# Spatial gating matmuls moved to split hi/lo operands with rescheduled gating steps, and a column-halved tail for the last FFN2 output tile

A Trainium2 kernel in raw Bass, reviewed for correctness before it was run.

## The reference

~~~python
import jax, jax.numpy as jnp
from jax import lax
import numpy as np
D_MODEL = 2048
BATCH = 1
SEQ = 256
DEPTH = 1
CHUNK = 64
N_MEM = 256
MIX_WIDTH = D_MODEL
W_A = MIX_WIDTH // 2
G_A = 8
GA_DIM = W_A // G_A
SGU_BLOCK = 128
W_B = MIX_WIDTH - W_A
H_B = 8
DH_B = W_B // H_B
Q_BLOCK = 128
X_HEADS = 4
X_DH = D_MODEL // X_HEADS
D_FF = 5632
EPS = 1e-6
kernel_name = "hybrid_sgu_stickbreak_macaron_block"
def rmsnorm(x, g):
    xf = x.astype(jnp.float32)
    y = xf * lax.rsqrt(jnp.mean(xf * xf, axis=-1, keepdims=True) + EPS)
    return (y * g.astype(jnp.float32)).astype(x.dtype)
def layernorm(x, g, b):
    xf = x.astype(jnp.float32)
    mu = jnp.mean(xf, axis=-1, keepdims=True)
    var = jnp.mean(jnp.square(xf - mu), axis=-1, keepdims=True)
    y = (xf - mu) * lax.rsqrt(var + EPS)
    return (y * g.astype(jnp.float32) + b.astype(jnp.float32)).astype(x.dtype)
def swiglu(x, w_in, w_out):
    gate, up = jnp.split(x @ w_in, 2, axis=-1)
    return (jax.nn.silu(gate) * up) @ w_out
def spatial_gating_unit(za, ln_g, ln_b, w_s, b_s):
    bsz, seq, _ = za.shape
    u, v = jnp.split(za, 2, axis=-1)
    v = layernorm(v.reshape(bsz, seq, G_A, GA_DIM),
                  ln_g.reshape(G_A, GA_DIM), ln_b.reshape(G_A, GA_DIM))
    v = v.reshape(bsz, seq // SGU_BLOCK, SGU_BLOCK, G_A, GA_DIM)
    cidx = jnp.arange(SGU_BLOCK) // CHUNK
    mask = cidx[None, :] <= cidx[:, None]
    w = jnp.where(mask[None], w_s, jnp.zeros((), w_s.dtype))
    mixed = jnp.einsum('gts,bnsgc->bntgc', w, v) + b_s.T[:, :, None]
    return u * mixed.reshape(bsz, seq, W_A)
def stick_breaking_attention(q, k, v):
    seq = q.shape[1]
    q = q * (DH_B ** -0.5)
    outs = []
    for i in range(seq // Q_BLOCK):
        end = (i + 1) * Q_BLOCK
        q_blk = q[:, i * Q_BLOCK:end]
        k_pre, v_pre = k[:, :end], v[:, :end]
        z = jnp.einsum('bqhd,bkhd->bhqk', q_blk, k_pre).astype(jnp.float32)
        t_pos = i * Q_BLOCK + jnp.arange(Q_BLOCK)
        s_pos = jnp.arange(end)
        causal = s_pos[None, :] < t_pos[:, None]
        log_beta = jax.nn.log_sigmoid(z)
        log_1m = jnp.where(causal, jax.nn.log_sigmoid(-z), 0.0)
        rest = lax.cumsum(log_1m, axis=3, reverse=True) - log_1m
        a = jnp.where(causal, jnp.exp(log_beta + rest), 0.0)
        outs.append(jnp.einsum('bhqk,bkhd->bqhd', a.astype(v.dtype), v_pre))
    return jnp.concatenate(outs, axis=1)
def memory_cross_attention(xn, memn, w_cq, w_ckv, w_co):
    bsz, seq, _ = xn.shape
    q = (xn @ w_cq).reshape(bsz, seq, X_HEADS, X_DH) * (X_DH ** -0.5)
    k, v = jnp.split(memn @ w_ckv, 2, axis=-1)
    k = k.reshape(bsz, N_MEM, X_HEADS, X_DH)
    v = v.reshape(bsz, N_MEM, X_HEADS, X_DH)
    s = jnp.einsum('bshd,bmhd->bhsm', q, k).astype(jnp.float32)
    p = jax.nn.softmax(s, axis=-1).astype(v.dtype)
    o = jnp.einsum('bhsm,bmhd->bshd', p, v).reshape(bsz, seq, D_MODEL)
    return o @ w_co
def setup_inputs(seed: int = 0) -> dict:
    key = jax.random.key(seed)
    ks = jax.random.split(key, 32)
    f32 = jnp.float32
    def w(k, shape, fan_in):
        return jax.random.normal(k, shape, f32) * (fan_in ** -0.5)
    def gain(k, shape):
        return 1.0 + 0.05 * jax.random.normal(k, shape, f32)
    L = DEPTH
    return {
        "x": jax.random.normal(ks[0], (BATCH, SEQ, D_MODEL), f32),
        "mem": jax.random.normal(ks[1], (BATCH, N_MEM, D_MODEL), f32),
        "ffn1_norm": gain(ks[2], (L, D_MODEL)),
        "ffn1_w_in": w(ks[3], (L, D_MODEL, 2 * D_FF), D_MODEL),
        "ffn1_w_out": w(ks[4], (L, D_FF, D_MODEL), D_FF),
        "mix_norm": gain(ks[5], (L, D_MODEL)),
        "w_mix_in": w(ks[6], (L, D_MODEL, 2 * W_A + 3 * W_B), D_MODEL),
        "ln_v_gain": gain(ks[7], (L, W_A)),
        "ln_v_bias": 0.02 * jax.random.normal(ks[8], (L, W_A), f32),
        "spatial_w": w(ks[9], (L, G_A, SGU_BLOCK, SGU_BLOCK), SGU_BLOCK),
        "spatial_b": 1.0 + 0.1 * jax.random.normal(ks[10], (L, G_A, SGU_BLOCK), f32),
        "gnorm_a": gain(ks[11], (L, W_A)),
        "gnorm_b": gain(ks[12], (L, W_B)),
        "w_mix_out": w(ks[13], (L, MIX_WIDTH, D_MODEL), MIX_WIDTH),
        "cross_norm": gain(ks[14], (L, D_MODEL)),
        "mem_norm": gain(ks[15], (L, D_MODEL)),
        "w_cq": w(ks[16], (L, D_MODEL, D_MODEL), D_MODEL),
        "w_ckv": w(ks[17], (L, D_MODEL, 2 * D_MODEL), D_MODEL),
        "w_co": w(ks[18], (L, D_MODEL, D_MODEL), D_MODEL),
        "ffn2_norm": gain(ks[19], (L, D_MODEL)),
        "ffn2_w_in": w(ks[20], (L, D_MODEL, 2 * D_FF), D_MODEL),
        "ffn2_w_out": w(ks[21], (L, D_FF, D_MODEL), D_FF),
        "final_norm": gain(ks[22], (D_MODEL,)),
    }
def reference(x, mem, ffn1_norm, ffn1_w_in, ffn1_w_out, mix_norm, w_mix_in,
              ln_v_gain, ln_v_bias, spatial_w, spatial_b, gnorm_a, gnorm_b,
              w_mix_out, cross_norm, mem_norm, w_cq, w_ckv, w_co,
              ffn2_norm, ffn2_w_in, ffn2_w_out, final_norm):
    bsz, seq, _ = x.shape
    h = x
    for l in range(DEPTH):
        h = h + 0.5 * swiglu(rmsnorm(h, ffn1_norm[l]), ffn1_w_in[l], ffn1_w_out[l])
        z = rmsnorm(h, mix_norm[l]) @ w_mix_in[l]
        za = jax.nn.gelu(z[..., :2 * W_A])
        q, k, v = jnp.split(z[..., 2 * W_A:], 3, axis=-1)
        y_a = spatial_gating_unit(za, ln_v_gain[l], ln_v_bias[l], spatial_w[l], spatial_b[l])
        y_b = stick_breaking_attention(q.reshape(bsz, seq, H_B, DH_B),
                                       k.reshape(bsz, seq, H_B, DH_B),
                                       v.reshape(bsz, seq, H_B, DH_B)).reshape(bsz, seq, W_B)
        y = jnp.concatenate([rmsnorm(y_a, gnorm_a[l]), rmsnorm(y_b, gnorm_b[l])], axis=-1)
        h = h + y @ w_mix_out[l]
        h = h + memory_cross_attention(rmsnorm(h, cross_norm[l]), rmsnorm(mem, mem_norm[l]),
                                       w_cq[l], w_ckv[l], w_co[l])
        h = h + 0.5 * swiglu(rmsnorm(h, ffn2_norm[l]), ffn2_w_in[l], ffn2_w_out[l])
    return rmsnorm(h, final_norm)
_drawn_inputs = setup_inputs
def setup_inputs(seed=0):
    import zlib
    import numpy as np
    out = dict(_drawn_inputs(seed))
    spreads = {}
    factors = {'ln_v_gain': 3.582,
     'ln_v_bias': 8.0,
     'cross_norm': 8.0,
     'mem_norm': 8.0,
     'ffn2_norm': 4.025}
    for name, (base, spread) in spreads.items():
        noise = np.random.default_rng([zlib.crc32(name.encode()), seed]).standard_normal(out[name].shape)
        drawn = base * np.exp(spread * noise) if base else spread * noise
        out[name] = __import__('jax').numpy.asarray(drawn.astype(out[name].dtype))
    for name, factor in factors.items():
        out[name] = (out[name] * factor).astype(out[name].dtype)
    return out
~~~

## The kernel before

This version passed the check below.

Parts that the change does not touch are left out, as marked.

~~~python
from contextlib import ExitStack
import concourse.bass as bass
from concourse import mybir
from concourse.alu_op_type import AluOpType as ALU
P = 128
D = 2048
TOK = 256
FF = 5632
W_GROUP = 1024
HEADS_B = 8
EPS = 1e-6
CH = 512
NT = TOK // P
UK = 2
RING = 4
DC = D // CH
KT = D // P
U8 = KT // UK
FKT = FF // P
U22 = FKT // UK
WARM = 8
FJ = FF // CH
OUT_SCALE = float(D) ** -0.5
FFN1_IN = 0
FFN1_OUT = FFN1_IN + 2 * FJ * U8
MIX_IN = FFN1_OUT + DC * U22
CKV = MIX_IN + 10 * U8
MIX_OUT = CKV + 2 * DC * U8
CQ = MIX_OUT + DC * U8
CO = CQ + DC * U8
FFN2_IN = CO + DC * U8
FFN2_OUT = FFN2_IN + 2 * FJ * U8
UNITS = FFN2_OUT + DC * U22
MIX_COLS = [1024, 1536, 0, 512, 2048, 3072, 2560, 3584, 4096, 4608]
CKV_COLS = [D + CH * c for c in range(DC)] + [CH * c for c in range(DC)]
FILLS = [("x", U8), ("hid1", FJ), ("h1", DC), ("ya0", 1), ("ya1", 1), ("yb0", 1), ("yb1", 1),
         ("h2", DC)] + [(f"cq{k}", 1) for k in range(DC)] + [("h3", DC), ("hid2", FJ)]
PE_FILLS = [("h2", 1)]
TURNS = [("hid1", FJ), ("h1", DC), ("qk", 4), ("ya0", 1), ("ya1", 1), ("ck0", 1), ("yb0", 1),
         ("ck1", 1), ("yb1", 1), ("ck2", 1), ("ck3", 1), ("h2", DC - 1)] + [(f"cq{k}", 1) for k in range(DC)] + [
         ("h3", DC), ("hid2", FJ)]
AUX = ["sgu0", "sgu1"]
# ... lines 43 to 45 left out
STATS = ["x", "h1", "ln0", "ln1", "mem", "ya", "yb", "h2", "h3", "out0", "out1"]
SQUARES = [("x", DC), ("h1", DC), ("mem", DC), ("ya", 2), ("yb", 2), ("h2", DC), ("h3", DC),
           ("out", DC - 1)]
GAIN_ROWS = [("ffn1_norm", 16), ("mix_norm", 16), ("gnorm_a", 8), ("gnorm_b", 8), ("cross_norm", 16),
             ("mem_norm", 16), ("ffn2_norm", 16), ("spatial_b", 8)]
GAIN_AT = {}
for _name, _rows in GAIN_ROWS:
    GAIN_AT[_name] = sum(r for _, r in GAIN_ROWS[:len(GAIN_AT)])
N_GAINS = sum(r for _, r in GAIN_ROWS)
STAGED = [("qk", 4), ("ck", DC), ("cq", DC)]
RESIDUAL = [("x", 1), ("h1", DC), ("h2", DC), ("h3", DC), ("out", DC)]
VALUES = [("bv", 2), ("cv", DC)]
# ... lines 58 to 63 left out
    raise KeyError(name)
def split_number(name, k=0):
    return number(FILLS, name, k)
Y_FILLS = ["ya0", "ya1", "yb0", "yb1"]
Y_AT = [(0, 4), (1, 4), (6, 4), (7, 4)]
MEM_AT = [(1, 6), (3, 2), (4, 2), (5, 0)]
H3_AT = [(2, 7), (3, 1), (4, 1)]
Y_GAINS = [GAIN_AT["gnorm_a"], GAIN_AT["gnorm_a"] + 4, GAIN_AT["gnorm_b"], GAIN_AT["gnorm_b"] + 4]
FIRST_PAIR = ([(side, u) for u in range(5) for side in range(2)] + [(0, u) for u in range(5, U8)]
              + [(1, u) for u in range(5, U8)])
X_AT = [FIRST_PAIR.index((0, u)) for u in range(U8)]
HALVED = 3
HEAD_PAIR = ([(0, u) for u in range(U8 - 2)] + [(1, u) for u in range(5)] + [(0, u) for u in range(U8 - 2, U8)]
             + [(1, u) for u in range(5, U8)])
HEAD_END = HEAD_PAIR.index((0, U8 - 1)) + 1
OUT_DVE = [slice(0, 256), slice(256, 2 * CH), slice(3 * CH, D)]
CO_PAIR = [(c, 2 * head + i) for heads in ((0, 1), (2,), (3,)) for c in range(2) for head in heads
           for i in range(2)]
def ring_distance(u, after_long):
    if u >= RING or not after_long:
        return RING
    return U22 % RING if u < U22 % RING else U22 % RING + RING
def slot_loads(base, slot):
    n, at = 0, 0
    while at < base:
        length = U22 if FFN1_OUT <= at < MIX_IN or at >= FFN2_OUT else U8
        n += len(range(slot, length, RING))
        at += length
    return n
def encoder_block(nc, x, x_cols, mem, mem_cols, first_cols, ws_cols, ffn1_w_in, ffn1_w_out, w_mix_in,
                  ln_v_gain, ln_v_bias, w_mix_out, w_cq, w_ckv, w_co, ffn2_w_in, ffn2_w_out,
# ... lines 95 to 97 left out
    ACT = mybir.ActivationFunctionType
    AX = mybir.AxisListType.X
    ctx = ExitStack()
    with ctx:
        def sb(name, shape, dt=f32, scope=ctx):
            return scope.enter_context(nc.sbuf_tensor(name, shape, dt))
        def sem(name):
            return ctx.enter_context(nc.semaphore(name))
# ... lines 106 to 133 left out
        tri = sb("tri", [P, P])
        ones = sb("ones", [P, P])
        later = sb("later", [P, P])
        tri_r = sb("tri_r", [P, P], f32r)
        ones_r = sb("ones_r", [P, P], f32r)
        with ExitStack() as region:
            x_t = sb("x_t", [P, KT, TOK], f32, region)
        with ExitStack() as region:
            mem_t = sb("mem_t", [P, KT, TOK], f32, region)
        with ExitStack() as region:
            hid_hi = sb("hid_hi", [P, FKT - KT, TOK], f32r, region)
            hid_lo = sb("hid_lo", [P, FKT - KT, TOK], f32r, region)
        with ExitStack() as region:
            qk_t = sb("qk_t", [P, 2 * HEADS_B, TOK], f32, region)
            uv = sb("uv", [P, NT, 2 * W_GROUP], f32, region)
            with ExitStack() as inner:
                vb = sb("vb", [P, NT, W_GROUP], f32, inner)
                z = sb("z", [P, 2, 384], f32, inner)
                sp = sb("sp", [P, 2, 384], f32, inner)
                ex = sb("ex", [P, 2, 384], f32, inner)
                sp_lo = sb("sp_lo", [P, 2, 384], f32r, inner)
                with ExitStack() as early:
                    ws_t = sb("ws_t", [P, 8, P], f32, early)
                with ExitStack() as late:
                    sp_hi = sb("sp_hi", [P, 2, 384], f32r, late)
            with ExitStack() as inner:
                q_hi = sb("q_hi", [P, 4, TOK], f32r, inner)
                q_lo = sb("q_lo", [P, 4, TOK], f32r, inner)
                prob = sb("prob", [P, NT, TOK], f32, inner)
                p_hi = sb("p_hi", [P, NT, TOK], f32r, inner)
                p_lo = sb("p_lo", [P, NT, TOK], f32r, inner)
# ... lines 165 to 168 left out
        bounce = nc.dram_tensor("bounce", (sum(n for _, n in TURNS), TOK, CH), f32, kind="Internal").ap()
# ... lines 170 to 175 left out
        acc = ctx.enter_context(nc.psum_tensor("acc", [P, 2 * NT, CH], f32))
        tp = ctx.enter_context(nc.psum_tensor("tp", [P, 4, TOK], f32))
        aux = ctx.enter_context(nc.psum_tensor("aux", [P, 2, CH], f32))
# ... lines 179 to 206 left out
        ones_set = sem("ones_set")
        consts = sem("consts")
        silu_done = sem("silu_done")
        hid_done = sem("hid_done")
        staged = sem("staged")
        gelu_done = sem("gelu_done")
        val_done = sem("val_done")
        res_done = sem("res_done")
        sq_done = sem("sq_done")
        half_squared = sem("half_squared")
        stat_in = sem("stat_in")
        stat_out = sem("stat_out")
        v_norm = sem("v_norm")
        v_affine = sem("v_affine")
        ws_done = sem("ws_done")
        ya_done = sem("ya_done")
        qk_done = sem("qk_done")
        z_done = sem("z_done")
        log_done = sem("log_done")
        sp_masked = sem("sp_masked")
        sums_ready = sem("sums_ready")
        sp_hi_done = sem("sp_hi_done")
        sp_lo_done = sem("sp_lo_done")
        ex_done = sem("ex_done")
        exp_done = sem("exp_done")
        ex_masked = sem("ex_masked")
        yb_done = sem("yb_done")
        nmax_done = sem("nmax_done")
        prob_exp = sem("prob_exp")
        prob_done = sem("prob_done")
        k_hi_done = sem("k_hi_done")
# ... lines 238 to 258 left out
        def _(eng):
            def load(w, index, first, u, after_long=False, wait=True):
                if wait:
                    eng.wait_ge(w_lo_done, first + (u - ring_distance(u, after_long) + 1))
                elif u < HALVED:
                    eng.dma_start(raw[:, u, 0], w[u, :, 0:CH]).then_inc(first_w_in[u], 16)
                    eng.dma_start(raw[:, u, 1], w[u, :, CH:2 * CH]).then_inc(w_loaded[u], 16)
                    return
                eng.dma_start(raw[:, u % RING].rearrange("p k n -> p (k n)"),
                              w[bass.ds(index, 1)].rearrange("a p n -> p (a n)")
                              ).then_inc(w_loaded[u % RING], 16)
            def send(turn, src, ready, count):
                eng.wait_ge(ready, count)
                eng.dma_start(bounce[bass.ds(turn, 1)].rearrange("a (t p) n -> p (a t) n", p=P), src
                              ).then_inc(sent, 16)
            def fetch(turn, first=False):
                eng.wait_ge(sent, 16 * turn + 16)
                if not first:
                    eng.wait_ge(turned, turn)
                for q in range(4):
                    eng.dma_start(xs[32 * q:32 * q + 32],
                                  bounce[bass.ds(turn, 1), :, q * P:(q + 1) * P].rearrange(
                                      "a (b j) n -> j (a b) n", j=32)).then_inc(fetched, 16)
            def chunk(w, index, base, after_long=False, late=None, early=None, first=False, last=None,
                      before=None):
                for u in range(U8):
# ... lines 285 to 304 left out
            def ffn_in(w, base, hid, late=None, last=None):
                if base == FFN1_IN:
                    for p in range(2 * U8):
                        if p and p in X_AT:
                            load_x_t(X_AT.index(p))
                        load(w, p, base, p, wait=p >= RING)
                        if 6 <= p < 6 + DC:
                            load_x(p - 6)
# ... lines 313 to 468 left out
        def _(eng):
# ... lines 470 to 566 left out
            eng.wait_ge(ones_set, 1)
            eng.activation(nmax[:, 0:1], ones[:, 0:1], ACT.Copy).then_inc(act_self, 1)
            steps[0] += 1
            def first_pair_of_x(silu):
                for p in range(2 * U8):
                    if p == 0:
                        eng.wait_ge(first_w_in[0], 16)
                        eng.activation(w_hi[:, 0, 0], raw[:, 0, 0], ACT.Copy).then_inc(first_hi, 1)
                        eng.wait_ge(gains_in, 16)
                        eng.wait_ge(x_t_in[0], 16)
                        eng.activation(a_hi[:, 1], x_t[:, 1], ACT.Copy, scale=gains[:, 1:2]).then_inc(t_hi, 1)
                        eng.wait_ge(w_loaded[0], 16)
                        eng.activation(w_hi[:, 0, 1], raw[:, 0, 1], ACT.Copy).then_inc(w_hi_done, 1)
                        continue
                    if p in X_AT:
                        x_hi(X_AT.index(p))
                    if p < HALVED:
                        eng.wait_ge(first_w_in[p], 16)
                        eng.activation(w_hi[:, p, 0], raw[:, p, 0], ACT.Copy).then_inc(first_hi, 1)
                        eng.wait_ge(w_loaded[p], 16)
                        eng.activation(w_hi[:, p, 1], raw[:, p, 1], ACT.Copy).then_inc(w_hi_done, 1)
                        continue
                    split(FFN1_IN, p // U8, p % U8, wait=p >= RING)
                    if 10 <= p < 10 + DC:
                        q = p - 10
# ... lines 592 to 596 left out
            def gelu(c, done):
                eng.wait_ge(w_used, done)
                for t in range(NT):
                    last = eng.activation(uv[:, t, MIX_COLS[c]:MIX_COLS[c] + CH], acc[:, NT * (c % 2) + t],
                                          ACT.Gelu_apprx_tanh, scale=rstd[:, stat("h1"), t:t + 1])
                last.then_inc(gelu_done, 1)
            for c in range(10):
                first = MIX_IN + U8 * c
                for u in range(U8):
                    split(MIX_IN, c, u, after_long=c == 0)
                    if u == 0 and c == 2:
                        eng.wait_ge(stat_out, stat("h1") + 1)
                        gelu(0, MIX_IN + HEAD_END)
                    if u == 1 and 2 <= c <= 5:
                        mem_part_hi(c - 2)
                    if u == 1 and 5 <= c <= 6:
                        eng.wait_ge(ya_done, c - 4)
                        squares("ya", c - 5, uv[:, :, (c - 5) * CH:(c - 4) * CH])
                    if u == 3 and 2 <= c <= 4:
                        gelu(c - 1, first)
                    if (c, u) in MEM_AT:
                        q = MEM_AT.index((c, u))
                        eng.wait_ge(mem_in, 16 * q + 16)
                        squares("mem", q, memq[:])
                    if u == 3 and 5 <= c <= 8:
                        to_stage(first - U8, (c - 1) % 2, "h1",
                                 sent, 16 * (number(TURNS, "qk", c - 6) + 1 if c > 5
                                             else number(TURNS, "h1", 3) + 1))
                    if u == 4 and c == 0:
                        residual_squares("h1", DC - 1)
                    if u == 2 and c == 1:
                        fill_hi(turned, number(TURNS, "h1", 3) + 1, a_hi[:, 3 * 4:4 * 4],
                                GAIN_AT["mix_norm"] + 3 * 4)
            for c in range(2 * DC):
                first = CKV + U8 * c
                for u in range(U8):
# ... lines 633 to 635 left out
                    if u == 0 and c == 0:
                        eng.activation(tri_r[:], tri[:], ACT.Copy).then_inc(sums_ready, 1)
                        eng.activation(ones_r[:], ones[:], ACT.Copy).then_inc(sums_ready, 1)
                    if u == 1 and 1 <= c <= 4:
                        eng.wait_ge(ex_done, c)
# ... lines 641 to 656 left out
                    if u == 6 and c < 4:
                        eng.wait_ge(sp_masked, c + 1)
                        eng.activation(sp_hi[:], sp[:], ACT.Copy).then_inc(sp_hi_done, 1)
                    if u == 5 and c == 4:
                        eng.wait_ge(yb_done, 4)
# ... lines 662 to 680 left out
            def keys_hi(head):
                eng.wait_ge(w_used, CQ)
                eng.wait_ge(turned, number(TURNS, f"ck{head}") + 1)
                eng.activation(k_hi(head), mem_k[:, 4 * head:4 * head + 4], ACT.Copy).then_inc(k_hi_done, 1)
            def values_hi(head):
                eng.wait_ge(w_used, CQ)
# ... lines 687 to 689 left out
            def queries_hi(head):
                if head:
                    eng.wait_ge(aux_full, AUX.index(f"s{head - 1}") + 1)
                fill_hi(turned, number(TURNS, f"cq{head}") + 1, q_hi[:])
            def prob_t_hi(head):
                eng.wait_ge(aux_full, AUX.index(f"pt{head}") + 1)
                eng.activation(p_hi[:], aux4[:, 2:4], ACT.Copy).then_inc(p_hi_done, 1)
            def head_out_hi(head):
                eng.wait_ge(aux_full, AUX.index(f"o{head}") + 1)
                eng.activation(a_hi[:, 4 * head:4 * head + 4], aux4, ACT.Copy).then_inc(o_hi, 1)
            for c in range(DC):
                for u in range(U8):
# ... lines 702 to 791 left out
        def _(eng):
# ... lines 793 to 883 left out
            def ffn_out(base, hidden, hid, name, hi, lo, gain):
# ... lines 885 to 895 left out
                with eng.Fori(1, DC) as n:
                    for u in range(U22):
                        split(u, base + U22 * n + u)
                        if u == 3:
                            eng.wait_ge(w_used, base + U22 * n)
                            if hi is not None:
                                eng.wait_ge(sent, 16 * number(TURNS, hid, FJ - 1) + 16 * n)
# ... lines 903 to 923 left out
            def first_pair_of_x():
                for p in range(2 * U8):
                    if p == 0:
                        eng.tensor_scalar(a_hi[:, 0], first_x, gains[:, 0:1], None, ALU.mult
                                          ).then_inc(first_x_hi, 1)
                        for k, src, ready in ((0, first_x, first_x_hi), (1, x_t[:, 1], t_hi)):
# ... lines 930 to 935 left out
                            eng.tensor_tensor(w_lo[:, 0, k], raw[:, 0, k], w_hi[:, 0, k].bitcast(f32),
                                              ALU.subtract).then_inc((first_lo, w_lo_done)[k], 1)
                        continue
                    if p in X_AT:
                        x_lo(X_AT.index(p))
                    if p < HALVED:
                        eng.wait_ge(first_hi, 1 + p)
                        eng.tensor_tensor(w_lo[:, p, 0], raw[:, p, 0], w_hi[:, p, 0].bitcast(f32),
                                          ALU.subtract).then_inc(first_lo, 1)
                        eng.wait_ge(w_hi_done, p + 1)
                        eng.tensor_tensor(w_lo[:, p, 1], raw[:, p, 1], w_hi[:, p, 1].bitcast(f32),
                                          ALU.subtract).then_inc(w_lo_done, 1)
                        continue
                    split(p, p)
# ... lines 950 to 952 left out
            ffn_out(FFN1_OUT, hidden, "hid1", "h1", a_hi, a_lo, GAIN_AT["mix_norm"])
            def normalise_v(half):
                v = uv[:, :, W_GROUP + half * CH:W_GROUP + (half + 1) * CH]
                k = stat(f"ln{half}")
                eng.wait_ge(gelu_done, half + 1)
                for t in range(NT):
                    for g in range(4):
# ... lines 960 to 964 left out
                eng.tensor_scalar(tot[:, k, 0:8], mv[:, :, 1], 1.0, EPS, ALU.mult, ALU.add
                                  ).then_inc(stat_in, 1)
            def apply_v(half):
                v = uv[:, :, W_GROUP + half * CH:W_GROUP + (half + 1) * CH]
                k = stat(f"ln{half}")
# ... lines 970 to 976 left out
                last.then_inc(v_norm, 1)
            def gate_half(half):
                eng.wait_ge(aux_full, AUX.index(f"sgu{half}") + 1)
                eng.wait_ge(gelu_done, 3 + half)
                for g in range(4):
                    u = uv[:, :, (4 * half + g) * P:(4 * half + g + 1) * P]
                    m = aux4[:, g].rearrange("p (t c) -> p t c", t=NT)
                    at = GAIN_AT["spatial_b"] + 4 * half + g
                    last = eng.scalar_tensor_tensor(out=u, in0=m, scalar=gains[:, at:at + 1], in1=u,
                                                    op0=ALU.add, op1=ALU.mult)
                chain(last)
                eng.sem_inc(ya_done, 1)
                eng.sem_inc(aux_read, 1)
            for c in range(10):
                first = MIX_IN + U8 * c
                for u in range(U8):
                    split(u, first + u)
                    if u == 6 and 2 <= c <= 3:
                        apply_v(c - 2)
                    if u == 1 and 2 <= c <= 5:
                        mem_part_lo(c - 2)
                    if u == 1 and c == 7:
                        eng.wait_ge(stat_out, stat("ya") + 1)
                        for t in range(NT):
                            y = uv[:, t, 0:W_GROUP]
                            last = eng.tensor_scalar(y, y, rstd[:, stat("ya"), t:t + 1], None, ALU.mult)
                        last.then_inc(ya_done, 1)
                    if u == 4 and c == 5:
                        mean_square("mem", DC, D)
                    if u == 2 and c == 6:
                        mean_square("ya", 2, W_GROUP)
                    if u == 3 and c == 0:
                        residual(MIX_IN, 1, DC - 1, 0.5)
                    if u == 3 and c == 9:
                        values(first, 0, "h1", vb[:, :, 0:CH])
                    if u in (2, 7) and c == 2:
                        normalise_v((2, 7).index(u))
                    if u == 5 and 4 <= c <= 5:
                        gate_half(c - 4)
                    if u == 6 and c == 0:
                        mean_square("h1", DC, D)
                    if u == 1 and c == 1:
                        turn_fill("h1", DC - 1, number(TURNS, "h1", DC - 1))
                    if u == 2 and c == 1:
                        fill_lo(split_number("h1", 3), a_lo[:, 12:16], a_hi[:, 12:16],
                                GAIN_AT["mix_norm"] + 12)
                    if u == 3 and c == 3:
                        eng.wait_ge(ws_in, 16)
                        eng.memset(ws_t[64:P, :, 0:64], 0.0).then_inc(ws_done, 1)
                    if u == 0 and 6 <= c <= 9:
                        at = (0, HEADS_B, 4, HEADS_B + 4)[c - 6]
                        turn(number(TURNS, "qk", c - 6), qk_t[:, at:at + 4])
            def masked_softplus(j):
                eng.wait_ge(log_done, j + 1)
# ... lines 1031 to 1039 left out
            for c in range(2 * DC):
                first = CKV + U8 * c
                for u in range(U8):
# ... lines 1043 to 1049 left out
                    if u == 1 and 1 <= c <= 4:
                        eng.wait_ge(aux_full, AUX.index(f"cum{c - 1}") + 1)
                        for b, cols in ((0, slice(0, TOK)), (1, slice(TOK, 384))):
                            n = cols.stop - cols.start
# ... lines 1054 to 1072 left out
                    if u == 3 and 1 <= c <= 4:
                        eng.wait_ge(aux_full, AUX.index(f"av{c - 1}") + 1)
                        mixed = aux[:, 0].rearrange("p (a t d) -> p a t d", a=2, t=NT)
                        for t in range(NT):
# ... lines 1077 to 1087 left out
                    if u == 5 and c < 4:
                        eng.wait_ge(aux_full, AUX.index(f"z{c}") + 1)
                        chain(eng.tensor_scalar(z[:], aux[:, :, 0:384], P ** -0.5, None, ALU.mult))
                        eng.sem_inc(z_done, 1)
# ... lines 1092 to 1227 left out
            def last_residual(t, cols):
                c = h[:, t, slice(D - CH + cols.start, D - CH + cols.stop)]
                eng.scalar_tensor_tensor(out=c, in0=acc[:, NT + t, cols], scalar=0.5, in1=c, op0=ALU.mult,
                                         op1=ALU.add).then_inc(last_done, 1)
            def last_mean(t, parts):
                eng.wait_ge(sq_done, number(SQUARES, "out", DC - 2) + 1)
                eng.wait_ge(eps_set, 1)
                eng.wait_ge(last_sq, t + 1)
                k = stat(f"out{t}")
                eng.tensor_reduce(out=tot[:, k, 0:1], in_=out_sq[:, t, 0:1 + parts], axis=AX, op=ALU.add
                                  ).then_inc(out_stat, 1)
            eng.wait_ge(last_ready, 1)
            last_residual(0, slice(0, CH))
            eng.wait_ge(last_done, 1)
            eng.tensor_tensor(stage[:, 0], h[:, 0, D - CH:D], final_gain[:, 0, D - CH:D], ALU.mult
                              ).then_inc(last_scaled, 1)
            last_mean(0, DC)
            eng.wait_ge(last_ready, 2)
            last_residual(1, slice(0, CH // 2))
            last_residual(1, slice(CH // 2, CH))
            eng.wait_ge(last_done, 3)
            half = h[:, 1, D - CH // 2:D]
            chain(eng.scalar_tensor_tensor(out=stage[:, 1, 0:CH // 2], in0=half, scalar=1.0 / D, in1=half,
                                           op0=ALU.mult, op1=ALU.mult, accum_out=out_sq[:, 1, DC + 1:DC + 2]))
            last_mean(1, DC + 1)
            eng.wait_ge(out_rstd, 2)
            for cols in OUT_DVE[:2]:
                eng.tensor_scalar(h[:, 1, cols], h[:, 1, cols], rstd[:, stat("out1"), 0:1], None, ALU.mult
                                  ).then_inc(out_dve, 1)
            cols = OUT_DVE[2]
            eng.scalar_tensor_tensor(out=h[:, 1, cols], in0=h[:, 1, cols], scalar=rstd[:, stat("out1"), 0:1],
                                     in1=final_gain[:, 0, cols], op0=ALU.mult, op1=ALU.mult
                                     ).then_inc(out_dve, 1)
        @block.tensor
        def _(eng):
            def products(unit, slot, k_of, acc_at, start, stop):
                eng.wait_ge(w_lo_done, unit + 1)
                for i in range(UK):
                    x_hi, x_lo = k_of(i)
# ... lines 1267 to 1295 left out
            def ffn_out(base, in_base, hi, lo, hid, name):
                def k_tile(k):
                    return (hi[:, k], lo[:, k]) if k < KT else (hid_hi[:, k - KT], hid_lo[:, k - KT])
                def unit(n, u, acc_at):
# ... lines 1300 to 1304 left out
                    if u == U22 - 2:
                        eng.wait_ge(t_read, number(FILLS, hid, FJ - 1) + 1)
                    unit(0, u, 0)
                with eng.Fori(1, DC if name != "out" else DC - 1) as n:
                    eng.wait_ge(res_done, number(RESIDUAL, name) - 1 + n)
                    for u in range(U22):
                        unit(n, u, n % 2)
                if name != "out":
                    return
                n = DC - 1
                eng.wait_ge(res_done, number(RESIDUAL, name) - 1 + n)
                for u in range(U22 - RING):
                    unit(n, u, n % 2)
                for t in range(NT):
                    rows = slice(t * P, (t + 1) * P)
                    for u in range(U22 - RING, U22):
                        eng.wait_ge(w_lo_done, base + U22 * n + u + 1)
                        for i in range(UK):
                            x_hi, x_lo = k_tile(UK * u + i)
                            dst = acc[:, NT * (n % 2) + t]
                            eng.matmul(dst, x_hi[:, rows], w_hi[:, u % RING, i], start=False, stop=False)
                            eng.matmul(dst, x_hi[:, rows], w_lo[:, u % RING, i], start=False, stop=False)
                            last = eng.matmul(dst, x_lo[:, rows], w_hi[:, u % RING, i], start=False,
                                              stop=u == U22 - 1 and i == UK - 1)
                    last.then_inc(last_ready, 1)
            def fill_h(name, res, n):
                eng.wait_ge(res_done, number(RESIDUAL, res, n) + 1)
                eng.wait_ge(t_read, number(FILLS, name, n))
                fill(lambda k, t: h[:, t, CH * n + k * P:CH * n + (k + 1) * P])
            eng.wait_ge(ones_set, 1)
            for _ in range(WARM):
                eng.matmul(aux[:, 0, 0:P], ones[:], ones[:], start=True, stop=True)
            eng.wait_ge(consts, 2)
            def by_part(p, tiles, x_hi_in, w_hi_in, x_lo_in, w_lo_in):
                side, u = FIRST_PAIR[p]
                def part(x, w, start=False):
                    for k in tiles:
                        for t in range(NT):
                            last = eng.matmul(acc[:, NT * side + t], x[:, k, t * P:(t + 1) * P],
                                              w[:, p % RING, k - UK * u], start=start and k == 0, stop=False)
# ... lines 1345 to 1352 left out
            def first_pair_of_x():
                by_part(0, [0], (first_x_hi, 1), (first_hi, 1), (first_lo, 1), (first_lo, 2))
                by_part(0, [1], (t_hi, 1), (w_hi_done, 1), (t_read, 1), (w_lo_done, 1)).then_inc(w_used, 1)
                for p in range(1, 2 * U8):
                    side, u = FIRST_PAIR[p]
# ... lines 1358 to 1363 left out
                    if p < 6:
                        by_part(p, [UK * u, UK * u + 1], (t_hi, u + 1), (w_hi_done, p + 1), (t_read, u + 1),
                                (w_lo_done, p + 1)).then_inc(w_used, 1)
                        continue
                    eng.wait_ge(t_read, number(FILLS, "x", u) + 1)
# ... lines 1369 to 1374 left out
                    if u == 0:
                        eng.wait_ge(res_done, number(RESIDUAL, name, 2 + c) + 1)
                    if u % 2 == 0 and c == 0:
                        eng.wait_ge(t_read, number(FILLS, name, u // 2) + 1)
                    products(base + pos, pos % RING, lambda i: (hi[:, UK * u + i], lo[:, UK * u + i]), c,
                             u == 0, u == U8 - 1)
            head_pair(MIX_IN, a_hi, a_lo, "h1")
            for c in range(2, 10):
                first = MIX_IN + U8 * c
                if 2 <= c <= 5:
                    eng.wait_ge(gelu_done, c - 1)
                if 6 <= c:
                    eng.wait_ge(staged, number(STAGED, "qk", c - 6) + 1)
                for u in range(U8):
                    unit_d(first, u, a_hi, a_lo, c % 2)
                    if u == 1 and 4 <= c <= 5:
                        half = c - 4
                        eng.wait_ge(v_affine, half + 1)
                        if half == 0:
                            eng.wait_ge(ws_done, 1)
                        else:
                            eng.wait_ge(aux_read, AUX.index("sgu1"))
                        for g in range(4):
                            at = W_GROUP + (4 * half + g) * P
                            last = eng.matmul(aux4[:, g].rearrange("p (t c) -> p t c", t=NT),
                                              ws_t[:, 4 * half + g], uv[:, :, at:at + P],
                                              start=True, stop=True)
                        last.then_inc(aux_full, 1)
            for c in range(2 * DC):
                first = CKV + U8 * c
                if c <= 5:
                    eng.wait_ge(val_done, c + 1)
                else:
                    eng.wait_ge(staged, number(STAGED, "ck", c - 6) + 1)
                for u in range(U8):
                    if c == 0 and u % 2 == 0:
                        eng.wait_ge(mem_lo, u // 2 + 1)
                    unit_d(first, u, b_hi, b_lo, c % 2)
                    if u == 1 and c < 4:
                        if c % 2 == 0:
                            eng.wait_ge(turned, number(TURNS, "qk", 3) + 1)
                        eng.wait_ge(aux_read, AUX.index(f"z{c}"))
                        for a in range(2):
                            q_t, k_t = qk_t[:, 2 * c + a], qk_t[:, HEADS_B + 2 * c + a]
                            eng.matmul(aux[:, a, 0:TOK], k_t[:, 0:P], q_t, start=True, stop=True)
                            last = eng.matmul(aux[:, a, TOK:384], k_t[:, P:TOK], q_t[:, P:TOK],
                                              start=True, stop=True)
                        last.then_inc(aux_full, 1)
                    if u == 5 and c < 4:
                        if c == 0:
                            eng.wait_ge(sums_ready, 2)
                        eng.wait_ge(sp_lo_done, c + 1)
                        eng.wait_ge(aux_read, AUX.index(f"cum{c}"))
                        front = aux[:, 0].rearrange("p (a n) -> p a n", a=2)
                        back = aux[:, 1, 0:TOK].rearrange("p (a n) -> p a n", a=2)
# ... lines 1430 to 1434 left out
                        eng.matmul(back, tri_r[:], sp_lo[:, :, TOK:384], start=False, stop=True
                                   ).then_inc(aux_full, 1)
                    if u == 7 and c < 4:
                        eng.wait_ge(ex_masked, c + 1)
                        eng.wait_ge(val_done, number(VALUES, "bv", 1) + 1)
                        eng.wait_ge(aux_read, AUX.index(f"av{c}"))
                        mixed = aux[:, 0].rearrange("p (a t d) -> p a t d", a=2, t=NT)
                        for a in range(2):
# ... lines 1443 to 1447 left out
                            last = eng.matmul(mixed[:, a, 1], ex[:, a, TOK:384], vb[:, 1, head],
                                              start=False, stop=True)
                        last.then_inc(aux_full, 1)
            for c in range(DC):
                first = MIX_OUT + U8 * c
# ... lines 1453 to 1460 left out
            def scores(head):
                eng.wait_ge(t_hi, split_number(f"cq{head}") + 1)
                eng.wait_ge(k_lo_done, head + 1)
                eng.wait_ge(aux_read, AUX.index(f"s{head}"))
                for t in range(NT):
                    rows = slice(t * P, (t + 1) * P)
# ... lines 1467 to 1471 left out
                    for k in range(4):
                        last = eng.matmul(aux4[:, t], q_lo[:, k, rows], k_hi(head)[:, k], start=False,
                                          stop=k == 3)
                last.then_inc(aux_full, 1)
            def transpose_probs(head):
                eng.wait_ge(prob_done, head + 1)
                for m in range(NT):
                    for t in range(NT):
                        last = eng.transpose(aux4[:, 2 + m, t * P:(t + 1) * P],
                                             prob[:, t, m * P:(m + 1) * P], ident[:])
                last.then_inc(aux_full, 1)
            def head_out(head):
                eng.wait_ge(aux_read, AUX.index(f"pt{head}"))
                eng.wait_ge(p_hi_done, head + 1)
                eng.wait_ge(v_lo_done, head + 1)
                for k in range(4):
# ... lines 1488 to 1491 left out
                    if k == 0:
                        eng.wait_ge(aux_read, AUX.index(f"o{head}"))
                    for m in range(NT):
                        last = eng.matmul(aux4[:, k], v_hi(head)[:, m, cols], p_lo[:, m], start=False,
                                          stop=m == NT - 1)
                last.then_inc(aux_full, 1)
            for c in range(DC):
                first = CQ + U8 * c
# ... lines 1500 to 1580 left out
def kernel(**inputs):
# ... lines 1582 to 1587 left out
    for name, a in lay_out(inputs).items():
        arrays["in_" + name] = a
        args.append(nc.dram_tensor("in_" + name, a.shape, mybir.dt.from_np(a.dtype),
                                   kind="ExternalInput").ap())
    out = nc.dram_tensor("out_h", (1, TOK, D), mybir.dt.float32, kind="ExternalOutput").ap()
# ... lines 1593 to 1596 left out
~~~

## The change

The spatial gating matmuls, until now plain fp32, become three f32r products (hi·hi, hi·lo, lo·hi). ScalarE makes the rounded halves and VectorE the remainders, in scratch that shares space with the later attention buffers, and gating, squares and scaling move a few units later to give those splits time. At the end of FFN2, the last three k-tiles of the second token tile are computed by column halves, with the second half's remainder going to the idle `aux` bank. VectorE can then start the final residual from `acc` while TensorE finishes, and add the `aux` part afterwards.

~~~diff
--- before.py
+++ after.py
@@ -75,8 +75,9 @@
 HALVED = 3
 HEAD_PAIR = ([(0, u) for u in range(U8 - 2)] + [(1, u) for u in range(5)] + [(0, u) for u in range(U8 - 2, U8)]
              + [(1, u) for u in range(5, U8)])
 HEAD_END = HEAD_PAIR.index((0, U8 - 1)) + 1
+LAST_HALVED = 3
 OUT_DVE = [slice(0, 256), slice(256, 2 * CH), slice(3 * CH, D)]
 CO_PAIR = [(c, 2 * head + i) for heads in ((0, 1), (2,), (3,)) for c in range(2) for head in heads
            for i in range(2)]
 def ring_distance(u, after_long):
@@ -145,8 +146,13 @@
             hid_lo = sb("hid_lo", [P, FKT - KT, TOK], f32r, region)
         with ExitStack() as region:
             qk_t = sb("qk_t", [P, 2 * HEADS_B, TOK], f32, region)
             uv = sb("uv", [P, NT, 2 * W_GROUP], f32, region)
+            with ExitStack() as inner:
+                ws_hi = sb("ws_hi", [P, 8, P], f32r, inner)
+                ws_lo = sb("ws_lo", [P, 8, P], f32r, inner)
+                gv_hi = sb("gv_hi", [P, NT, CH], f32r, inner)
+                gv_lo = sb("gv_lo", [P, NT, CH], f32r, inner)
             with ExitStack() as inner:
                 vb = sb("vb", [P, NT, W_GROUP], f32, inner)
                 z = sb("z", [P, 2, 384], f32, inner)
                 sp = sb("sp", [P, 2, 384], f32, inner)
@@ -218,8 +224,12 @@
         stat_out = sem("stat_out")
         v_norm = sem("v_norm")
         v_affine = sem("v_affine")
         ws_done = sem("ws_done")
+        ws_hi_done = sem("ws_hi_done")
+        ws_lo_done = sem("ws_lo_done")
+        gv_hi_done = sem("gv_hi_done")
+        gv_lo_done = sem("gv_lo_done")
         ya_done = sem("ya_done")
         qk_done = sem("qk_done")
         z_done = sem("z_done")
         log_done = sem("log_done")
@@ -608,9 +618,19 @@
                         eng.wait_ge(stat_out, stat("h1") + 1)
                         gelu(0, MIX_IN + HEAD_END)
                     if u == 1 and 2 <= c <= 5:
                         mem_part_hi(c - 2)
-                    if u == 1 and 5 <= c <= 6:
+                    if u == 0 and c == 4:
+                        eng.wait_ge(ws_done, 1)
+                        eng.activation(ws_hi[:], ws_t[:], ACT.Copy).then_inc(ws_hi_done, 1)
+                    if u == 4 and 4 <= c <= 5:
+                        half = c - 4
+                        eng.wait_ge(v_affine, half + 1)
+                        if half == 1:
+                            eng.wait_ge(aux_full, AUX.index("sgu0") + 1)
+                        at = W_GROUP + half * CH
+                        eng.activation(gv_hi[:], uv[:, :, at:at + CH], ACT.Copy).then_inc(gv_hi_done, 1)
+                    if u == 6 and 5 <= c <= 6:
                         eng.wait_ge(ya_done, c - 4)
                         squares("ya", c - 5, uv[:, :, (c - 5) * CH:(c - 4) * CH])
                     if u == 3 and 2 <= c <= 4:
                         gelu(c - 1, first)
@@ -994,26 +1014,36 @@
                     if u == 6 and 2 <= c <= 3:
                         apply_v(c - 2)
                     if u == 1 and 2 <= c <= 5:
                         mem_part_lo(c - 2)
-                    if u == 1 and c == 7:
+                    if u == 2 and c == 4:
+                        eng.wait_ge(ws_hi_done, 1)
+                        eng.tensor_tensor(ws_lo[:], ws_t[:], ws_hi[:].bitcast(f32), ALU.subtract
+                                          ).then_inc(ws_lo_done, 1)
+                    if u == 5 and 4 <= c <= 5:
+                        half = c - 4
+                        eng.wait_ge(gv_hi_done, half + 1)
+                        at = W_GROUP + half * CH
+                        eng.tensor_tensor(gv_lo[:], uv[:, :, at:at + CH], gv_hi[:].bitcast(f32), ALU.subtract
+                                          ).then_inc(gv_lo_done, 1)
+                    if u == 6 and c == 7:
                         eng.wait_ge(stat_out, stat("ya") + 1)
                         for t in range(NT):
                             y = uv[:, t, 0:W_GROUP]
                             last = eng.tensor_scalar(y, y, rstd[:, stat("ya"), t:t + 1], None, ALU.mult)
                         last.then_inc(ya_done, 1)
                     if u == 4 and c == 5:
                         mean_square("mem", DC, D)
-                    if u == 2 and c == 6:
+                    if u == 7 and c == 6:
                         mean_square("ya", 2, W_GROUP)
                     if u == 3 and c == 0:
                         residual(MIX_IN, 1, DC - 1, 0.5)
                     if u == 3 and c == 9:
                         values(first, 0, "h1", vb[:, :, 0:CH])
                     if u in (2, 7) and c == 2:
                         normalise_v((2, 7).index(u))
-                    if u == 5 and 4 <= c <= 5:
-                        gate_half(c - 4)
+                    if u == 2 and 5 <= c <= 6:
+                        gate_half(c - 5)
                     if u == 6 and c == 0:
                         mean_square("h1", DC, D)
                     if u == 1 and c == 1:
                         turn_fill("h1", DC - 1, number(TURNS, "h1", DC - 1))
@@ -1244,10 +1274,14 @@
             last_mean(0, DC)
             eng.wait_ge(last_ready, 2)
             last_residual(1, slice(0, CH // 2))
             last_residual(1, slice(CH // 2, CH))
+            eng.wait_ge(last_ready, 3)
             eng.wait_ge(last_done, 3)
             half = h[:, 1, D - CH // 2:D]
+            eng.scalar_tensor_tensor(out=half, in0=aux[:, 0, 0:CH // 2], scalar=0.5, in1=half, op0=ALU.mult,
+                                     op1=ALU.add).then_inc(last_done, 1)
+            eng.wait_ge(last_done, 4)
             chain(eng.scalar_tensor_tensor(out=stage[:, 1, 0:CH // 2], in0=half, scalar=1.0 / D, in1=half,
                                            op0=ALU.mult, op1=ALU.mult, accum_out=out_sq[:, 1, DC + 1:DC + 2]))
             last_mean(1, DC + 1)
             eng.wait_ge(out_rstd, 2)
@@ -1316,18 +1350,33 @@
                 for u in range(U22 - RING):
                     unit(n, u, n % 2)
                 for t in range(NT):
                     rows = slice(t * P, (t + 1) * P)
-                    for u in range(U22 - RING, U22):
-                        eng.wait_ge(w_lo_done, base + U22 * n + u + 1)
-                        for i in range(UK):
-                            x_hi, x_lo = k_tile(UK * u + i)
-                            dst = acc[:, NT * (n % 2) + t]
-                            eng.matmul(dst, x_hi[:, rows], w_hi[:, u % RING, i], start=False, stop=False)
-                            eng.matmul(dst, x_hi[:, rows], w_lo[:, u % RING, i], start=False, stop=False)
-                            last = eng.matmul(dst, x_lo[:, rows], w_hi[:, u % RING, i], start=False,
-                                              stop=u == U22 - 1 and i == UK - 1)
-                    last.then_inc(last_ready, 1)
+                    dst = acc[:, NT * (n % 2) + t]
+                    def last_products(tiles, cols, to, start=False, stop=False):
+                        for k in tiles:
+                            u, i = k // UK, k % UK
+                            if i == 0:
+                                eng.wait_ge(w_lo_done, base + U22 * n + u + 1)
+                            x_hi, x_lo = k_tile(k)
+                            eng.matmul(to, x_hi[:, rows], w_hi[:, u % RING, i, cols],
+                                       start=start and k == tiles[0], stop=False)
+                            eng.matmul(to, x_hi[:, rows], w_lo[:, u % RING, i, cols], start=False,
+                                       stop=False)
+                            last = eng.matmul(to, x_lo[:, rows], w_hi[:, u % RING, i, cols], start=False,
+                                              stop=stop and k == tiles[-1])
+                        return last
+                    if t < NT - 1:
+                        last_products(range(FKT - RING * UK, FKT), slice(0, CH), dst, stop=True
+                                      ).then_inc(last_ready, 1)
+                        continue
+                    half = slice(0, CH // 2)
+                    last_products(range(FKT - RING * UK, FKT - LAST_HALVED), slice(0, CH), dst)
+                    last_products(range(FKT - LAST_HALVED, FKT), half, dst[:, half], stop=True
+                                  ).then_inc(last_ready, 1)
+                    half = slice(CH // 2, CH)
+                    last_products(range(FKT - LAST_HALVED, FKT), half, aux[:, 0, 0:CH // 2], start=True,
+                                  stop=True).then_inc(last_ready, 1)
             def fill_h(name, res, n):
                 eng.wait_ge(res_done, number(RESIDUAL, res, n) + 1)
                 eng.wait_ge(t_read, number(FILLS, name, n))
                 fill(lambda k, t: h[:, t, CH * n + k * P:CH * n + (k + 1) * P])
@@ -1386,20 +1435,22 @@
                 if 6 <= c:
                     eng.wait_ge(staged, number(STAGED, "qk", c - 6) + 1)
                 for u in range(U8):
                     unit_d(first, u, a_hi, a_lo, c % 2)
-                    if u == 1 and 4 <= c <= 5:
+                    if u == 6 and 4 <= c <= 5:
                         half = c - 4
-                        eng.wait_ge(v_affine, half + 1)
                         if half == 0:
-                            eng.wait_ge(ws_done, 1)
+                            eng.wait_ge(ws_lo_done, 1)
                         else:
                             eng.wait_ge(aux_read, AUX.index("sgu1"))
+                        eng.wait_ge(gv_lo_done, half + 1)
                         for g in range(4):
-                            at = W_GROUP + (4 * half + g) * P
-                            last = eng.matmul(aux4[:, g].rearrange("p (t c) -> p t c", t=NT),
-                                              ws_t[:, 4 * half + g], uv[:, :, at:at + P],
-                                              start=True, stop=True)
+                            dst = aux4[:, g].rearrange("p (t c) -> p t c", t=NT)
+                            cols = slice(g * P, (g + 1) * P)
+                            eng.matmul(dst, ws_hi[:, 4 * half + g], gv_hi[:, :, cols], start=True, stop=False)
+                            eng.matmul(dst, ws_hi[:, 4 * half + g], gv_lo[:, :, cols], start=False, stop=False)
+                            last = eng.matmul(dst, ws_lo[:, 4 * half + g], gv_hi[:, :, cols], start=False,
+                                              stop=True)
                         last.then_inc(aux_full, 1)
             for c in range(2 * DC):
                 first = CKV + U8 * c
                 if c <= 5:
~~~

## The check

The check is the build for the chip, then a run in the instruction-level simulator with its race detector on. The run must end, and the outputs must be finite and agree with the reference within bounds. The ways it can end:

A. it passes
B. a data race: two accesses to the same memory (SBUF, PSUM or DRAM) that nothing orders, a PSUM bank conflict among them
C. a semaphore race: a wait that different increments can meet, or an increment or clear that is not ordered with a wait and can change what the wait sees
D. deadlock or hang: instructions wait on each other for ever, whether the build finds the cycle, the simulator stops, or the run times out
E. NaN or inf turns up in an output or on the way
F. wrong values: finite, but they differ from the reference by more than the check allows
G. a read of memory that was never written or still holds another tile's data, or an access out of bounds
H. the build refuses the kernel: no space, an operand or instruction that the hardware rules do not allow, or a check of the builder such as low-precision accumulation
I. the chip stops the program with an error

## The review, before the run

**Scratch aliasing (highest risk).** The new `inner` scope starts where `vb` starts.
- In bytes from there, `ws_hi` is 0–4096, `ws_lo` to 8192, `gv_hi` to 12288 and `gv_lo` to 16384.
- In the old scope, `vb` is 0–8192, `z` to 11264, `sp` to 14336, `ex` to 17408, `sp_lo` to 20480 and `ws_t` to 24576. `ws_t`, the live source, is not overlapped.
- The first visible write to `vb` is `values(...)` at MIX c=9. VectorE has by then passed `gate_half(1)`, which waits `aux_full` 2, so the gating matmuls have ended.
- `z` is written by VectorE in CKV after that. ScalarE's softplus and exp work should follow `z_done`, though those lines are hidden.
- Older bytes here belong to `hid_lo`. ScalarE's `w_used` waits in `gelu` put FFN1_OUT behind it.
- Peak space is unchanged: 32 KiB + 24 KiB against 56 KiB for `hid_hi` and `hid_lo`.
- A hidden tenant of this range during MIX, such as the LN gain tiles or `memq`, would be a race. None is visible.

**ws chain.** VectorE masks (`ws_done`), ScalarE waits it and writes `ws_hi`. VectorE waits `ws_hi_done` and writes `ws_lo`, and TensorE waits `ws_lo_done`. The DMA, memset and both splits are ordered transitively.

**gv chain.** `gv_hi` has one buffer for two halves.
- ScalarE at (5,4) waits `aux_full` ≥ 1. That follows the sgu0 matmuls, which themselves waited `gv_lo_done` 1, so VectorE's read of the first half is covered too.
- VectorE rewrites `gv_lo` at (5,5), after `gate_half(0)` at (5,2) waited the same count.
- TensorE's removed `v_affine` wait is implied by `gv_lo_done`.

**Deadlock, as (c,u).**
- Half 0: ScalarE (4,4), VectorE (4,5), TensorE (4,6), VectorE gate (5,2).
- Half 1: ScalarE (5,4), VectorE (5,5), TensorE (5,6), which needs `aux_read` 1 from (5,2), then gate (6,2).
- Squares at ScalarE (5,6) and (6,6) need `ya_done` 1 and 2. The mean is at VectorE (6,7) and the scale at (7,6). Each wait points backward in the unit order.
- `sq_done` order holds: the last `mem` square is (5,0), before `ya` at (5,6). `stat_in` order holds: `mem` at (5,4), `ya` at (6,7).
- The ya sends follow qk 3 in `TURNS`. That chunk is staged at ScalarE (8,3), after VectorE (7,6), so `ya_done` 3 cannot block weights it needs.

**PSUM in gating.** Each `g` runs start, middle, stop in sequence. A later start in the same bank clears only the bits of a finished group, which is safe by the Trainium skill's PSUM page. `aux_read` orders half 1 after VectorE's reads.

**FFN2 tail.**
- `FKT` = 44, so the tail is k 36–43. Tile t=1 does 36–40 at full width, 41–43 into `dst[:, half]`, then 41–43 of the other columns into `aux[:, 0, 0:256]` with a fresh start.
- k=41 is u=20, i=1, with no wait of its own, but k=40 already waited that unit. k=42 waits u=21.
- `last_ready` gets 3 increments against waits 1, 2, 3. `last_done` gets 4; VectorE waits 3 before the in-place add and 4 before the square.
- VectorE reads acc bank 3 while TensorE writes `aux`, a different bank. The last `aux` reader was cross-attention head 3, whose results feed CO, long before.
- The sum is right: 0.5·partial from `acc` plus 0.5·rest from `aux`. ScalarE should need only the first half of row 1, since VectorE accumulates the second half's square itself.

**Least trust.** Columns 256–511 of acc bank 3 are read although the only `stop=True` in that bank names columns 0–255. The PSUM page says stop has no hardware effect and allows a synchronised mid-group read. A simulator tracking groups by bank sees the group closed; one tracking by element could object. The hidden `cum` products appear to end with a subset of columns too, so there may be a precedent.

**Shapes and numerics.** The strided f32r moving operand resembles `sp_lo[:, :, TOK:384]`, already in use. Only lo·lo is dropped, as in the weight products here.

Chances: A 71%, B 11%, C 2%, D 4%, E 1%, F 4%, G 3%, H 3%, I 1%.
Forecast: A.

## The result

The version passed the check. It also gave the right result on a Trainium2 chip.

## Which parts matter

Each of these was run through the same check:

- the change without its part at lines 612 to 998 (from `if u == 1 and 5 <= c <= 6:`) of the kernel before: deadlocked ("DeadlockException: Deadlock detected! / simulate(): machine quiescent with 18 timeline(s) still parked — deadlock: /   core 0 I-1827: parked on SemWait { wait: SyncWait { sync_type: semaphore, id: 155, ant_name: Some("stat_in"), wait_mode: sem_ge_imm, wait_value: Some(5), wait_reg: None }, receive_overhead_ns: 35 }")
- the change without its part at lines 1320 to 1401 (from `for u in range(U22 - RING, U22):`) of the kernel before: deadlocked ("DeadlockException: Deadlock detected! / simulate(): machine quiescent with 7 timeline(s) still parked — deadlock: /   core 0 I-12402: parked on DeviceAcquire { device: Engine { engine: Pool, component: WAIT_STAGE }, role: OTHER, parts: DeviceParts { mask: 65535, mode: 0 } }")

## Why

Trips are written (c,u) in the MIX loop. `U8` is 8, and each engine does its weight split or product for the trip before the added steps.

**Gating handshake.** Half 0 runs ScalarE (4,4), VectorE (4,5), TensorE (4,6), VectorE gate (5,2). Half 1 runs ScalarE (5,4), VectorE (5,5), TensorE (5,6), gate (6,2). Every wait here whose producer is printed points to an earlier trip or to an earlier engine in the same chain; the increments of `v_affine` are in lines left out.

The first partial run removed both producers (lines 612 to 998) but kept TensorE's new waits and the moved gate. In that variant nothing increments `ws_lo_done`, so TensorE stops at (4,6), before its gating matmuls. `gate_half(0)` at VectorE (5,2) needs `aux_full` 1 from those matmuls. VectorE therefore never reaches `mean_square("mem", DC, D)` at (5,4). The printed wait, `stat_in` for 5, fits this, because `mem` is fifth in `STATS`.

That variant also restored the squares to (5,1). There ScalarE waits for `ya_done` 1 before its split at (5,2), while VectorE's gate comes after its own split of that unit. If that split waits for `w_hi_done`, as the first-pair code does, this is a second cycle. The run does not separate the two stops.

**The later moves.** `mean_square("ya", 2, W_GROUP)` precedes `gate_half` in VectorE's code. Left at (6,2), it would wait on squares that need `ya_done` 2, and the gate that gives it comes later in the same trip. That would hang if `mean_square` waits on `sq_done` as `last_mean` does; not run. At (6,7) it follows the gate, and the squares at (6,6) precede it.

**One `gv` buffer for two halves.** ScalarE at (5,4) waits `eng.wait_ge(aux_full, AUX.index("sgu0") + 1)`, so TensorE has finished with half 0. TensorE had itself waited `gv_lo_done` 1, so VectorE's read of `gv_hi` is also finished. Whether the weight ring alone would order this cannot be told, since `split` is left out; not run.

**Shared scratch.** The new tiles take 16 KiB from the start of `vb`, while `ws_t` starts 20 KiB in. The first visible `vb` write is at VectorE (9,3). VectorE has by then passed `gate_half(1)`, which waited for the last gating matmul. The race detector reported nothing, which also covers the lines left out.

**FFN2 tail.** `FKT` is 44, so k 36 to 40 run full width into acc bank 3. Then k 41 to 43 go to columns 0–255 of that bank, and for columns 256–511 to `aux` with a fresh start. Every k-tile reaches each column once. VectorE adds the two partial sums, each scaled by 0.5, which is what keeps the values right. Leaving out the `aux` add together with its wait for `last_done` 4 would give finite wrong values; not run.

`last_ready` gets one increment from t=0 and two from t=1, against waits of 1, 2 and 3. The second partial run restored all of TensorE's old code. VectorE still waits for 3, and the old loop gives one increment per t, two in all, and the printed code shows no other. That explains the hang, though the printed line shows only a Pool instruction that cannot acquire its wait stage.

`last_done` reaches 3 before the in-place add and 4 before the square, so both of these same-engine reads follow a semaphore.

Columns 256–511 of bank 3 are read with no `stop` of their own. The Trainium skill's PSUM page allows a synchronised read of a partial sum, and TensorE has moved to `aux` by then. The pass shows the simulator accepts it.

**Not settled.** No run removes a single wait, so which of the new waits are necessary is open.

## On a chip

A simulator pass alone leaves hardware effects open. Here the result states that the version also gave the right result on a Trainium2 chip. No more about that chip run is shown.

## The review in hindsight

The forecast A was right. What decided it was writing each handshake as a chain of (c,u) positions across the three engines, "Each wait points backward in the unit order", and counting `last_ready` as "3 increments against waits 1, 2, 3". Each partial run breaks one of those chains or counts, and both hang.

The byte offsets for the scratch closed the largest suspicion as far as the visible code allows, and the remaining doubt was stated openly as a hidden tenant. The place of least trust, the read of columns 256–511 without their own `stop`, was weighed against the right rule and proved harmless.

One thing could have been sharper. The review listed the new positions but did not ask what the old ones would have done. The squares at (5,1) and the mean at (6,2) would both conflict with the gate's new place if `split` and `mean_square`, which are left out, wait as the printed code of the same kind does. Those moves would then be part of the correctness and not only of the timing; no run tests them alone.

## What to carry to other kernels

When a handshake moves or gains stages, write producer and consumer as positions in each engine's program order and count increments against the highest wait. Both partial runs hung when one side kept its new waits and the other lost its increments. A parked wait in a deadlock report may be a consequence: the one printed first here was on `stat_in`, while reading the code points to `ws_lo_done`, which nothing increments in that variant. When a PSUM sum is split over two banks, check that each k-tile reaches each column once and that reads are ordered by semaphore; the PSUM page cited above says the hardware allows a synchronised read of an unfinished group, and here a `stop=True` in the same bank came before the read.
